# A change to a kernel

A Trainium2 kernel in raw Bass. Each change is traced through the code before it is run; then its result is given, and at the end why.

## The inputs

From the reference program:

~~~python
D_MODEL = 1024
BATCH = 1
SEQ = 512
DEPTH = 2
N_MIXERS = 2
N_SSM_LAYERS = (DEPTH + 1) // 2
N_ATTN_LAYERS = DEPTH // 2
SSM_EXPAND = 2
D_INNER = SSM_EXPAND * D_MODEL
SSM_HEAD_DIM = 64
SSM_HEADS = D_INNER // SSM_HEAD_DIM
SSM_GROUPS = 8
SSM_STATE = 128
SSM_CONV = 4
SSM_CHUNK = 128
SSM_CONV_DIM = D_INNER + 2 * SSM_GROUPS * SSM_STATE
SSM_IN_DIM = 2 * D_INNER + 2 * SSM_GROUPS * SSM_STATE + SSM_HEADS
ATTN_HEAD_DIM = 64
ATTN_HEADS = D_MODEL // (2 * ATTN_HEAD_DIM)
ATTN_V_DIM = 2 * ATTN_HEAD_DIM
Q_BLOCK = 128
D_FF = 2816
FFN_CONV = 3
RMS_EPS = 1e-6
kernel_name = "hybrid_ssd_diffattn_convffn"
_drawn_inputs = setup_inputs
def setup_inputs(seed: int = 0) -> dict:
    key = jax.random.key(seed)
    ks = jax.random.split(key, 24)
    f32 = jnp.float32
    def nrm(k, shape, scale):
        return jax.random.normal(k, shape, f32) * scale
    NS, NA = N_SSM_LAYERS, N_ATTN_LAYERS
    dt0 = jnp.exp(jax.random.uniform(ks[4], (NS, SSM_HEADS), f32, math.log(1e-3), math.log(1e-1)))
    return {
        "x": nrm(ks[0], (BATCH, SEQ, D_MODEL), 1.0),
        "ssm_w_in": nrm(ks[1], (NS, D_MODEL, SSM_IN_DIM), D_MODEL ** -0.5),
        "ssm_conv_w": nrm(ks[2], (NS, SSM_CONV, SSM_CONV_DIM), SSM_CONV ** -0.5),
        "ssm_conv_b": nrm(ks[3], (NS, SSM_CONV_DIM), 0.02),
        "ssm_dt_bias": dt0 + jnp.log(-jnp.expm1(-dt0)),
        "ssm_A_log": jnp.log(jax.random.uniform(ks[5], (NS, SSM_HEADS), f32, 1.0, 16.0)),
        "ssm_D": 1.0 + nrm(ks[6], (NS, SSM_HEADS), 0.1),
        "ssm_norm_g": 1.0 + nrm(ks[7], (NS, D_INNER), 0.1),
        "ssm_w_out": nrm(ks[8], (NS, D_INNER, D_MODEL), D_INNER ** -0.5),
        "attn_w_qkv": nrm(ks[9], (NA, D_MODEL, 3 * D_MODEL), D_MODEL ** -0.5),
        "attn_lambda_q1": nrm(ks[10], (NA, ATTN_HEAD_DIM), 0.1),
        "attn_lambda_k1": nrm(ks[11], (NA, ATTN_HEAD_DIM), 0.1),
        "attn_lambda_q2": nrm(ks[12], (NA, ATTN_HEAD_DIM), 0.1),
        "attn_lambda_k2": nrm(ks[13], (NA, ATTN_HEAD_DIM), 0.1),
        "attn_subln_g": 1.0 + nrm(ks[14], (NA, ATTN_V_DIM), 0.1),
        "attn_w_out": nrm(ks[15], (NA, D_MODEL, D_MODEL), D_MODEL ** -0.5),
        "norm_mix_pre": 1.0 + nrm(ks[16], (DEPTH, D_MODEL), 0.1),
        "norm_mix_post": 1.0 + nrm(ks[17], (DEPTH, D_MODEL), 0.1),
        "norm_ffn_pre": 1.0 + nrm(ks[18], (DEPTH, D_MODEL), 0.1),
        "norm_ffn_post": 1.0 + nrm(ks[19], (DEPTH, D_MODEL), 0.1),
        "ffn_w_up": nrm(ks[20], (DEPTH, D_MODEL, 2 * D_FF), D_MODEL ** -0.5),
        "ffn_conv_w": nrm(ks[21], (DEPTH, FFN_CONV, 2 * D_FF), FFN_CONV ** -0.5),
        "ffn_conv_b": nrm(ks[22], (DEPTH, 2 * D_FF), 0.02),
        "ffn_w_down": nrm(ks[23], (DEPTH, D_FF, D_MODEL), D_FF ** -0.5),
    }
def setup_inputs(seed=0):
    import zlib
    import numpy as np
    out = dict(_drawn_inputs(seed))
    spreads = {}
    factors = {}
    for name, (base, spread) in spreads.items():
        noise = np.random.default_rng([zlib.crc32(name.encode()), seed]).standard_normal(out[name].shape)
        drawn = base * np.exp(spread * noise) if base else spread * noise
        out[name] = __import__('jax').numpy.asarray(drawn.astype(out[name].dtype))
    for name, factor in factors.items():
        out[name] = (out[name] * factor).astype(out[name].dtype)
    return out
~~~

## The kernel

This version passes the check below. Parts that the changes do not touch are left out, as marked.

~~~python
import math
from contextlib import ExitStack, contextmanager
import numpy as np
import concourse.bass as bass
from concourse import mybir
F32 = mybir.dt.float32
F32R = mybir.dt.float32r
ALU = mybir.AluOpType
ACT = mybir.ActivationFunctionType
AX = mybir.AxisListType
P = 128
S = 512
# ... lines 13 to 15 left out
DI = 2 * D
YC = DI // P
NG, HG, HD = 8, 4, 64
HS = NG * HG
SSM_T, FFN_T = 4, 3
NH, DH = 8, 64
DFF = 2816
FC = DFF // P
HU = FC // 2
UW = HU * P
EPS = 1e-6
LINE = 4
LAMBDA_INIT = 0.8 - 0.6 * math.exp(-0.3 * 1)
MASKED = -1e30
NORM0 = 0
SSM0 = NORM0 + 8 * KC
SSMW = 4 * (SSM_T + 1) + 4
FFN0 = SSM0 + NG * SSMW
FFNW = 2 * (FFN_T + 1)
SUBLN = FFN0 + 2 * FC * FFNW
DTB = SUBLN + 1
ALOG = DTB + 1
NPAR = ALOG + 1
class Phase:
    def __init__(self, units, chunks, width, kind, prev):
        self.units, self.chunks, self.width, self.kind, self.prev = units, chunks, width, kind, prev
        self.U0 = prev.U0 + prev.units if prev else 0
        self.Q0 = prev.Q0 + prev.chunks if prev else 0
        self.before = {"in": 0, "out": 0}
        if prev:
            self.before = dict(prev.before)
            self.before[prev.kind] += prev.chunks
def phases():
    made, prev = [], None
    for units, chunks, width, kind in (
            (1 + 6 * NG, 1 + 6 * NG, KC * P, "in"), (2 * KC, KC, KC * P, "out"),
            (2 * FC, 2 * FC, KC * P, "in"), (2 * KC, KC, UW, "out"),
            (3 * NH, 3 * NH, KC * P, "in"), (KC, KC, KC * P, "out"),
            (2 * FC, 2 * FC, KC * P, "in"), (2 * KC, KC, UW, "out")):
        prev = Phase(units, chunks, width, kind, prev)
        made.append(prev)
    return made
class Chain:
    def __init__(self, sem):
        self.sem, self.n, self.dyn = sem, 0, 0
    def __call__(self, ins):
        ins.then_inc(self.sem, 1)
        self.n += 1
    def value(self):
        return self.n + self.dyn
    @contextmanager
    def loop(self, i, start, trips, per):
        first = self.n
        self.dyn = (i - start) * per
        yield
        assert self.n - first == per, (self.n - first, per)
        self.dyn = 0
        self.n = first + per * trips
def trunk(nc, x_in, w_mix, w_sout, w_up0, w_dn0, w_qkv, w_aout, w_up1, w_dn1, params, lam_in, out):
    ctx = ExitStack()
    with ctx:
        MIX, SOUT, UP0, DN0, QKV, AOUT, UP1, DN1 = PH = phases()
        dram_of = dict(zip(PH, (w_mix, w_sout, w_up0, w_dn0, w_qkv, w_aout, w_up1, w_dn1)))
        def sb(name, shape, dt=F32, scope=ctx):
            return scope.enter_context(nc.sbuf_tensor(name, shape, dt))
        def sem(name):
            return ctx.enter_context(nc.semaphore(name))
        x = sb("x", [P, KC, S])
        raw = sb("raw", [P, 2, UW])
        sb("lead_in", [P, 56 + LINE])
        w_hi = sb("w_hi", [P, 2, UW + 4 * LINE], F32R)[:, :, 0:UW]
        w_lo = sb("w_lo", [P, 2, UW + 4 * LINE], F32R)[:, :, 0:UW]
        sb("lead_out", [P, 72 - LINE])
        par = sb("par", [P, NPAR])
        lam_v = sb("lam_v", [P, 4 * DH])
        lam_p = sb("lam_p", [P, 2 * DH])
        lam_s = sb("lam_s", [P, 8])
        gsub = sb("gsub", [P, 1])
        slopes = sb("slopes", [P, NH])
        eps = sb("eps", [P, 1])
        ident = sb("ident", [P, P])
        ones = sb("ones", [P, P])
        mean_col = sb("mean_col", [P, 3])
        root = sb("root", [P, NB])
        spare = sb("spare", [P, 1])
        rcol = sb("rcol", [P, NB])
        rcol_hi, rcol_lo = sb("rcol_hi", [P, NB], F32R), sb("rcol_lo", [P, NB], F32R)
        diag_hi, diag_lo = sb("diag_hi", [P, NB, P], F32R), sb("diag_lo", [P, NB, P], F32R)
        ones_r = sb("ones_r", [P, P], F32R)
        r_pre = sb("r_pre", [P, S])
        ssq = sb("ssq", [P, S])
        sq = sb("sq", [P, 2, S])
        with ExitStack() as lap:
            first_raw = sb("first_raw", [P, 4, KC * P], scope=lap)
        hn_lo = sb("hn_lo", [P, KC, S], F32R)
        with ExitStack() as lap:
            mbuf = sb("mbuf", [P, KC, S], scope=lap)
        hn_hi = sb("hn_hi", [P, KC, S], F32R)
        with ExitStack() as lap:
            sq_all = sb("sq_all", [P, KC, S], scope=lap)
        with ExitStack() as ssm:
            sb("y_lead", [P, 7 * LINE], scope=ssm)
            with ExitStack() as lap:
                ybuf = sb("ybuf", [P, YC, S], scope=lap)
            y_lo = sb("y_lo", [P, YC, S], F32R, scope=ssm)
            with ExitStack() as lap:
                acs_bc = sb("acs_bc", [P, HG, S], scope=lap)
                sb("early_hi", [P, HG, S], scope=lap)
                xc = sb("xc", [P, 2, S], scope=lap)
                bT = sb("bT", [P, S], scope=lap)
                cT = sb("cT", [P, S], scope=lap)
                ug_s = sb("ug_s", [P, SSM_T - 1 + S], scope=lap)
                cv_s = sb("cv_s", [P, S], scope=lap)
                btok = sb("btok", [P, NB, P], scope=lap)
                xdd = sb("xdd", [P, NB, HG, HD], scope=lap)
            y_hi = sb("y_hi", [P, YC, S], F32R, scope=ssm)
            sb("gap", [P, 1024], scope=ssm)
            with ExitStack() as lap:
                d_v = sb("d_v", [HS, S], scope=lap)
                d_e = sb("d_e", [HS, S], scope=lap)
                d_z = sb("d_z", [HS, S], scope=lap)
                t_v, t_w, t_e, t_z, t_p = (sb(n, [P, NB * HS], scope=lap)
                                           for n in ("t_v", "t_w", "t_e", "t_z", "t_p"))
                d_acs = sb("d_acs", [HS, S], scope=lap)
                d_ea = sb("d_ea", [HS, 1], scope=lap)
                last_row = sb("last_row", [P, P], scope=lap)
            xdt = sb("xdt", [P, NB, HG, HD], scope=ssm)
            m_t = sb("m_t", [P, HG, S], scope=ssm)
            cs_t = sb("cs_t", [P, HG, S - P], scope=ssm)
            cbm = sb("cbm", [P, S], scope=ssm)
            prev = sb("prev", [P, NB - 1, HG, HD], scope=ssm)
            pdec = sb("pdec", [P, HG, HD], scope=ssm)
            yt = sb("yt", [P, 2, S], scope=ssm)
            zs = sb("zs", [P, 2, S], scope=ssm)
            tri = sb("tri", [P, P], scope=ssm)
            dt_tok = sb("dt_tok", [P, NB, HS], scope=ssm)
            nacs = sb("nacs", [P, NB, HS], scope=ssm)
            acs_tok = sb("acs_tok", [P, NB, HS], scope=ssm)
            wdec = sb("wdec", [P, NB, HS], scope=ssm)
            acs_g = sb("acs_g", [P, NB, HG], scope=ssm)
            ecs_bc = sb("ecs_bc", [P, HG, S], scope=ssm)
            sb("own_lead", [P, 112 + LINE], scope=ssm)
            own_raw = sb("own_raw", [P, KC * P], scope=ssm)
            own_hi, own_lo = sb("own_hi", [P, KC * P], F32R, scope=ssm), sb("own_lo", [P, KC * P], F32R, scope=ssm)
        with ExitStack() as ffn:
            sb("h_lead", [P, 6 * LINE], scope=ffn)
            h_hi = sb("h_hi", [P, FC, S], F32R, scope=ffn)
            h_lo = sb("h_lo", [P, FC, S], F32R, scope=ffn)
            sb("h_past", [P, 2 * LINE], scope=ffn)
            with ExitStack() as lap:
                ug_f = sb("ug_f", [P, FFN_T - 1 + S], scope=lap)
                cg = sb("cg", [P, S], scope=lap)
                cu = sb("cu", [P, S], scope=lap)
                sg = sb("sg", [P, S], scope=lap)
                hb = sb("hb", [P, S], scope=lap)
            fy_hi, fy_lo = sb("fy_hi", [P, 2, KC * P], F32R, scope=ffn), sb("fy_lo", [P, 2, KC * P], F32R, scope=ffn)
            fx_hi, fx_lo = sb("fx_hi", [P, 2, KC * P], F32R, scope=ffn), sb("fx_lo", [P, 2, KC * P], F32R, scope=ffn)
        with ExitStack() as att:
            sb("o_lead", [P, 5 * LINE], scope=att)
            o_hi = sb("o_hi", [P, NH, S], F32R, scope=att)
            o_lo = sb("o_lo", [P, NH, S], F32R, scope=att)
            qT = sb("qT", [P, 2, S], scope=att)
            kT = sb("kT", [P, 2, S], scope=att)
            vT = sb("vT", [P, 2, S], scope=att)
            vtok = sb("vtok", [P, 2, NB, P], scope=att)
            dist_i = sb("dist_i", [P, S], mybir.dt.int32, scope=att)
            dist = sb("dist", [P, S], scope=att)
            sc = sb("sc", [P, 2, 2, S], scope=att)
            pr = sb("pr", [P, 2, 2, S], scope=att)
            at = sb("at", [P, NB, S], scope=att)
            aT = sb("aT", [P, NB, S], scope=att)
            ob = sb("ob", [P, S], scope=att)
            on = sb("on", [P, S], scope=att)
            sb("o_past", [P, 3 * LINE], scope=att)
            with ExitStack() as lap:
                osq = sb("osq", [P, S], scope=lap)
                nmx = sb("nmx", [P, 2, 2], scope=lap)
                den = sb("den", [P, 2, 2], scope=lap)
                cf = sb("cf", [P, 2, 2], scope=lap)
            ay_hi, ay_lo = sb("ay_hi", [P, 2, KC * P], F32R, scope=att), sb("ay_lo", [P, 2, KC * P], F32R, scope=att)
            ax_hi, ax_lo = sb("ax_hi", [P, 2, KC * P], F32R, scope=att), sb("ax_lo", [P, 2, KC * P], F32R, scope=att)
        bank = [ctx.enter_context(nc.psum_tensor(f"bank{i}", [P, S], F32)) for i in range(2)]
        b_norm = ctx.enter_context(nc.psum_tensor("b_norm", [P, S], F32))
        b_x = ctx.enter_context(nc.psum_tensor("b_x", [P, 2, S], F32))
        b_cb = ctx.enter_context(nc.psum_tensor("b_cb", [P, S], F32))
        b_y = ctx.enter_context(nc.psum_tensor("b_y", [P, 2, S], F32))
        scores_in = (b_x, b_y)
        b_tr, b_pv = b_cb, b_norm
        scratch = nc.dram_tensor("scratch", [2, HS, S], F32).ap()
        par_in, lam_in_s, x_in_s = sem("par_in"), sem("lam_in_s"), [sem(f"x_in{m}") for m in range(KC)]
        raw_in, first_in = [sem("raw_in0"), sem("raw_in1")], [sem(f"first_in{j}") for j in range(4)]
        own_in = sem("own_in")
        acs_out, ecs_out, acs_in, ecs_in = sem("acs_out"), sem("ecs_out"), sem("acs_in"), sem("ecs_in")
        y_sent = sem("y_sent")
        hi_made, lo_made, unit_done = sem("hi_made"), sem("lo_made"), sem("unit_done")
        evac = {"in": sem("evac_in"), "out": sem("evac_out")}
        dve_done = sem("dve_done")
        consts = sem("consts")
        sq_ready, sq_added = sem("sq_ready"), sem("sq_added")
        part_done, part_squared, part_summed = sem("part_done"), sem("part_squared"), sem("part_summed")
        pre_squared, pre_added = sem("pre_squared"), sem("pre_added")
        part_added, part_added_pool = sem("part_added"), sem("part_added_pool")
        stat_ready, root_ready, diag_ready, bc_ready = (
            sem("stat_ready"), sem("root_ready"), sem("diag_ready"), sem("bc_ready"))
        rpre_copied = sem("rpre_copied")
        scaled, x_new = sem("scaled"), sem("x_new")
        hnhi_ready, hnlo_ready = sem("hnhi_ready"), sem("hnlo_ready")
        conv_ready = sem("conv_ready")
        dtv_ready, dtv_back, dt_ready, dt_back = (
            sem("dtv_ready"), sem("dtv_back"), sem("dt_ready"), sem("dt_back"))
        dt_in, dt_exp, al_exp, acs_ready, ecs_ready = (
            sem("dt_in"), sem("dt_exp"), sem("al_exp"), sem("acs_ready"), sem("ecs_ready"))
        dtr_ready, tok_ready, tot_ready, dec_in, dec_exp = (
            sem("dtr_ready"), sem("tok_ready"), sem("tot_ready"), sem("dec_in"), sem("dec_exp"))
        silu_ready = sem("silu_ready")
        trb_ready, trx_ready, cb_ready, st_ready, y_ready = (
            sem("trb_ready"), sem("trx_ready"), sem("cb_ready"), sem("st_ready"), sem("y_ready"))
        btok_ready, skip_ready, col_ready, seg_ready, seg_exp = (
            sem("btok_ready"), sem("skip_ready"), sem("col_ready"), sem("seg_ready"), sem("seg_exp"))
        xw_ready, cbm_ready, prev_ready, m_ready, cs_ready = (
            sem("xw_ready"), sem("cbm_ready"), sem("prev_ready"), sem("m_ready"), sem("cs_ready"))
        y_gated, ysq_ready, ysq_added, y_normed = (
            sem("y_gated"), sem("ysq_ready"), sem("ysq_added"), sem("y_normed"))
        yhi_ready, ylo_ready = sem("yhi_ready"), sem("ylo_ready")
        table_in = sem("table_in")
        gate_ready, hb_ready, hhi_ready, hlo_ready = (
            sem("gate_ready"), sem("hb_ready"), sem("hhi_ready"), sem("hlo_ready"))
        s_ready, s_taken, mx_ready, p_ready, a_ready, tr_ready, tr_copied = (
            sem("s_ready"), sem("s_taken"), sem("mx_ready"), sem("p_ready"),
# ... lines 245 to 254 left out
        for name in order:
            norm_no[name] = n
            n += {"group": NG, "head": NH}.get(name, 2 if name.startswith("post") else 1)
# ... lines 258 to 267 left out
        def halves_of(ph, j, first=False):
            if first and ph in WIDE and j < 4:
                own = ((ax_hi, ax_lo), (ay_hi, ay_lo)) if ph is QKV else ((fx_hi, fx_lo), (fy_hi, fy_lo))
                hi, lo = own[j // 2]
                return hi[:, j % 2, :], lo[:, j % 2, :]
# ... lines 273 to 277 left out
            return w_hi[:, slot, 0:ph.width], w_lo[:, slot, 0:ph.width]
# ... lines 279 to 284 left out
        def up_acc(ph, j, first=False):
# ... lines 286 to 288 left out
        def raw_of(ph, j, first=False):
# ... lines 290 to 329 left out
            raw_landed(act, ph, j, rep)
            if ph is AOUT and first and j in (2, 3):
                act.wait_ge(unit_done, QKV.U0 + 4)
            elif ph is AOUT and first and j in (4, 5):
                act.wait_ge(unit_done, U - 3)
            elif first and ph in WIDE and j < 4:
                act.wait_ge(unit_done, ph.U0 - (2 if j == 3 else 3))
            elif first and ph in WIDE and j in (4, 5):
                act.wait_ge(unit_done, U - 5)
            elif ph is MIX and first and j in (3, 4):
                act.wait_ge(unit_done, 2)
            elif own:
                act.wait_ge(unit_done, MIX.U0 + 3)
            elif not (isinstance(j, int) and U < 3):
                act.wait_ge(unit_done, U - 1)
            nc.scalar.activation(halves_of(ph, j if own else rep, own or first and j < 4)[0], raw_of(ph, rep, first and j < 4),
                                 ACT.Copy).then_inc(hi_made, 1)
        def split_lo(pool, ph, j, rep):
            hi, lo = halves_of(ph, rep, ph is AOUT and isinstance(j, int))
            pool.wait_ge(hi_made, ph.U0 + j + 1)
            nc.gpsimd.tensor_tensor(lo, raw[:, slot_of(ph, rep), 0:ph.width], hi.bitcast(F32),
                                    ALU.subtract).then_inc(lo_made, 1)
        def split_lo_dve(dve, ph, j, rep=None):
            rep = j if rep is None else rep
            first = ph in (MIX, AOUT) + WIDE and isinstance(j, int) and j < 4
            hi, lo = halves_of(ph, rep, first or ph is SOUT and isinstance(j, int) and j == 6)
            dve.wait_ge(hi_made, made_at(ph, j))
            nc.vector.tensor_tensor(lo, raw_of(ph, rep, first), hi.bitcast(F32),
                                    ALU.subtract).then_inc(lo_made, 1)
        def ahead(split, eng, ph, j, rep=None):
            if isinstance(j, int) and j >= ph.units:
                k = PH.index(ph) + 1
                if k < len(PH):
                    split(eng, PH[k], j - ph.units, j - ph.units)
            else:
                split(eng, ph, j, j if rep is None else rep)
        def wait_bank(pe, ph, j):
            pv = ph.prev
            if ph in (DN0, DN1) and isinstance(j, int) and j < 2:
                pe.wait_ge(evac["in"], pv.before["in"] + pv.chunks - 3 + j)
            elif ph is QKV and isinstance(j, int) and j in (4, 5):
                pe.wait_ge(evac["out"], pv.before["out"] + pv.chunks - 5 + j)
            elif isinstance(j, int) and j < 2:
                if pv is not None:
                    pe.wait_ge(evac[pv.kind], pv.before[pv.kind] + pv.chunks - 1 + j)
            else:
                pe.wait_ge(evac[ph.kind], ph.before[ph.kind] + j - 1)
        def wait_up_bank(pe, ph, j):
            pv = ph.prev
            if isinstance(j, int) and j in (4, 5):
                pe.wait_ge(evac["out"], pv.before["out"] + pv.chunks - 5 + j)
            else:
# ... lines 382 to 388 stand in the diff
        def in_unit(pe, ph, j, rep):
            pe.wait_ge(lo_made, ph.U0 + j + 1)
            if ph in (UP0, UP1):
                wait_up_bank(pe, ph, j)
                acc = up_acc(ph, rep)
            else:
                wait_bank(pe, ph, j)
                acc = acc_of(ph, rep)
            for c in range(KC):
                last = product(acc, slot_of(ph, rep), c, hn_hi[:, c, :], hn_lo[:, c, :],
                               c == 0, c == KC - 1)
            last.then_inc(unit_done, 1)
        def norm_stat(squares, mean):
            for b in range(NB):
                last = nc.tensor.matmul(b_norm[:, b:b + 1], squares[:, b * P:(b + 1) * P],
                                        mean_col[:, mean:mean + 1], start=True, stop=True)
            last.then_inc(stat_ready, 1)
        def norm_root(act, n):
            act.wait_ge(stat_ready, n + 1)
            nc.scalar.activation(root[:], b_norm[:, 0:NB], ACT.Sqrt, bias=eps[:]).then_inc(root_ready, 1)
        def norm_diag(dve, n, split=False):
            def on_diagonal(dst, r):
                return nc.vector.tensor_tensor(dst[:], ident[:].unsqueeze(1).to_broadcast([P, NB, P]),
                                               r.unsqueeze(2).to_broadcast([P, NB, P]), ALU.mult)
            dve.wait_ge(root_ready, n + 1)
            if not (isinstance(n, int) and n < 1):
                dve.wait_ge(diag_ready, n)
                dve.wait_ge(bc_ready, n)
            if not split:
                nc.vector.reciprocal(rcol[:], root[:]).then_inc(diag_ready, 1)
                return
            ch(nc.vector.reciprocal(rcol[:], root[:]))
            dve.wait_ge(dve_done, ch.value())
            ch(nc.vector.tensor_copy(rcol_hi[:], rcol[:]))
            dve.wait_ge(dve_done, ch.value())
            ch(nc.vector.tensor_tensor(rcol_lo[:], rcol[:], rcol_hi[:].bitcast(F32), ALU.subtract))
            ch(on_diagonal(diag_hi, rcol_hi[:].bitcast(F32)))
            dve.wait_ge(dve_done, ch.value())
            on_diagonal(diag_lo, rcol_lo[:].bitcast(F32)).then_inc(diag_ready, 1)
        def norm_bcast(pe, n, split=False):
            pe.wait_ge(diag_ready, n + 1)
            if split:
                nc.tensor.matmul(b_norm[:], ones_r[:], diag_hi[:].rearrange("p b t -> p (b t)"),
                                 start=True, stop=False)
                nc.tensor.matmul(b_norm[:], ones_r[:], diag_lo[:].rearrange("p b t -> p (b t)"),
                                 start=False, stop=True).then_inc(bc_ready, 1)
            else:
                for b in range(NB):
                    last = nc.tensor.matmul(b_norm[:, b * P:(b + 1) * P], rcol[:, b:b + 1].to_broadcast([P, P]),
                                            ident[:], start=True, stop=True)
                last.then_inc(bc_ready, 1)
        def square(act, name, m, rep, src):
            if isinstance(m, int) and m < 2:
                if name != "pre0":
                    act.wait_ge(stat_ready, norm_no[f"pre{int(name[4:]) - 1}"] + 1)
# ... lines 444 to 503 left out
        def pair_pe(pe, ph, b, hi, lo, tiles):
            k0 = 0
            pe.wait_ge(evac["out"], ph.before["out"] + 4)
            pe.wait_ge(evac["in"], ph.before["in"])
            if ph is not AOUT:
                k0 = tiles
                for s in range(2):
# ... lines 511 to 513 left out
                    for c in range(tiles):
                        for t in range(2):
                            last = product(part_acc(ph, t, s), slot_of(ph, u), c, hi[:, c, tokens(t)],
                                           lo[:, c, tokens(t)], c == 0, False)
                    last.then_inc(unit_done, 1)
            for t in range(2):
                for s in range(2):
# ... lines 521 to 525 left out
                    for c in range(tiles):
                        k = k0 + c
                        last = product(part_acc(ph, t, s), slot_of(ph, u), c, hi[:, k, tokens(t)], lo[:, k, tokens(t)],
# ... lines 529 to 668 left out
        def boundary_dve(dve, b, nxt=None):
# ... lines 670 to 688 left out
            def lo(t, m):
# ... lines 690 to 709 left out
            for t in range(2):
# ... lines 711 to 713 left out
                for m in range(KC):
                    lo(t, m)
# ... lines 716 to 750 left out
        def out_halves_pe(pe, ph, i, hi, lo, tiles, ready=None, mid=None):
            for q in range(4):
# ... lines 753 to 756 left out
                for c in range(tiles):
# ... lines 758 to 760 left out
                    last = product(acc_of(ph, s), slot_of(ph, q), c, hi[:, k, :], lo[:, k, :],
# ... lines 762 to 767 left out
        def sout_start(pe):
            def part(u, ks):
                m = u % 4
                for k in ks:
                    pe.wait_ge(ylo_ready, Y_ORDER.index(k) + 1)
                    last = product(sout_acc(m), slot_of(SOUT, u), k % KC, y_hi[:, k, :], y_lo[:, k, :],
                                   k == Y_ORDER[0], k == YC - 1, halves_of(SOUT, u, True))
# ... lines 775 to 777 left out
            first, rest, end = Y_ORDER[:KC], range(KC, YC - 2), range(YC - 2, YC)
            begin(0)
            wait_bank(pe, SOUT, 0)
            part(0, first).then_inc(unit_done, 1)
# ... lines 782 to 784 left out
            part(1, first).then_inc(unit_done, 1)
            begin(2)
            pe.wait_ge(cbm_ready, NG)
            part(2, first).then_inc(unit_done, 1)
# ... lines 789 to 791 left out
            part(3, first).then_inc(unit_done, 1)
            begin(4)
            part(4, rest[:2])
            pe.wait_ge(ysq_added, NG)
            norm_stat(yt[:, 0, :], 1)
            part(4, rest[2:])
            begin(5)
            part(5, rest[:2])
            norm_bcast(pe, norm_no["group"] + NG - 1, split=True)
            part(5, rest[2:])
            part(4, end).then_inc(unit_done, 1)
            part(5, end).then_inc(unit_done, 1)
            for u in (6, 7):
                begin(u)
                part(u, range(KC, YC)).then_inc(unit_done, 1)
        def out_chunk_act(act, ph, m, rep, b, units_before):
            act.wait_ge(unit_done, ph.U0 + units_before)
            if ph is SOUT and isinstance(m, int) and m < 4:
                acc = sout_acc(m)
            elif ph is AOUT and isinstance(m, int) and m < 4:
                acc = aout_acc(m)
            else:
                acc = acc_of(ph, rep)
            square(act, f"post{b}", m, rep, acc[:]).then_inc(sq_ready, 1)
            nc.scalar.activation(mbuf[:, m, :], acc[:], ACT.Copy).then_inc(evac["out"], 1)
# ... lines 817 to 879 left out
        def take_unit(dve, ph, j, rep, ug, taps, n_conv, first=False):
# ... lines 881 to 883 left out
            if ph is MIX and isinstance(j, int) and j < 7:
                acc = mix_acc(j)
            else:
                acc = up_acc(ph, rep, first) if ph in (UP0, UP1) else acc_of(ph, rep)[:]
            nc.vector.tensor_tensor(ug[:, taps - 1:taps - 1 + S], acc[:], r_pre[:],
# ... lines 889 to 925 left out
        def turn_pe(pe, g, first=False):
# ... lines 927 to 987 left out
        def segments(act, g, first=False, heads=range(HG)):
# ... lines 989 to 996 left out
            if HG - 1 in heads:
# ... lines 998 to 1002 left out
        def take_btok(act, g, first=False):
# ... lines 1004 to 1007 left out
        def mix_act(act, g, first=False, last=False):
# ... lines 1009 to 1039 left out
            if first:
                segments(act, g, True, range(HG // 2))
# ... lines 1042 to 1064 left out
            if first:
                split_hi(act, MIX, 9, 9)
                segments(act, g, True, range(HG // 2, HG))
# ... lines 1068 to 1079 left out
        def scale_c(eng, g):
# ... lines 1081 to 1084 left out
            eng.tensor_tensor(cs_t[:], cT[:, P:S].unsqueeze(1).to_broadcast([P, HG, S - P]),
                              ecs_bc[:, :, P:S], ALU.mult).then_inc(cs_ready, 1)
        def y_at(k):
            return ybuf[:, k, :]
# ... lines 1089 to 1147 left out
        def prev_dve(dve, g):
            dve.wait_ge(st_ready, g)
            dve.wait_ge(ecs_in, 16 * g)
            def st(c):
                return b_x[:, c // 2, (c % 2) * 2 * P:(c % 2) * 2 * P + 2 * P].rearrange("p (h d) -> p h d", h=HG)
            ch(nc.vector.tensor_copy(prev[:, 0, :, :], st(0)))
            for c in range(1, NB - 1):
                dve.wait_ge(dve_done, ch.value())
                ch(nc.vector.tensor_tensor(
                    pdec[:], prev[:, c - 1, :, :],
                    ecs_bc[:, :, (c + 1) * P - 1:(c + 1) * P].to_broadcast([P, HG, HD]), ALU.mult))
# ... lines 1159 to 1163 left out
        def decay_dve(dve, g):
            dve.wait_ge(seg_exp, g)
            dve.wait_ge(cbm_ready, g)
            nc.vector.tensor_tensor(m_t[:], m_t[:], cbm[:].unsqueeze(1).to_broadcast([P, HG, S]),
                                    ALU.mult).then_inc(m_ready, 1)
        def mix_dve(dve, g, first=False, last=False):
            if not first:
                dve.wait_ge(seg_ready, g)
                nc.vector.tensor_copy(acs_g[:], acs_tok[:, :, bass.ds(HG * g, HG)]).then_inc(col_ready, 1)
# ... lines 1173 to 1183 left out
            if first:
# ... lines 1185 to 1191 left out
                nc.vector.tensor_copy(acs_g[:], acs_tok[:, :, 0:HG]).then_inc(col_ready, 1)
# ... lines 1193 to 1216 left out
            for wgt, dst in ((dt_tok, xdt), (wdec, xdd)):
# ... lines 1218 to 1221 left out
                for half in range(2):
                    ins = nc.vector.tensor_tensor(
                        dst[:, 2 * half:2 * half + 2, :, :],
                        b_x[:, half, :].rearrange("p (c h d) -> p c h d", c=2, h=HG),
                        wgt[:, 2 * half:2 * half + 2, bass.ds(HG * g, HG)].unsqueeze(3).to_broadcast([P, 2, HG, HD]),
# ... lines 1227 to 1244 left out
        Y_ORDER = (4, 5, 6, 7, 0, 1, 2, 3) + tuple(range(YC // 2, YC))
        def y_split_act(act, ks):
            for k in ks:
                nc.scalar.activation(y_hi[:, k, :], y_at(k), ACT.Copy).then_inc(yhi_ready, 1)
        def y_split_dve(dve, ks):
            for k in ks:
                dve.wait_ge(yhi_ready, Y_ORDER.index(k) + 1)
                nc.vector.tensor_tensor(y_lo[:, k, :], y_at(k), y_hi[:, k, :].bitcast(F32),
                                        ALU.subtract).then_inc(ylo_ready, 1)
        def ffn_pe(pe, up, dn, layer):
# ... lines 1255 to 1258 left out
            with pe.Fori(2, FC // 2) as i:
                for r in range(4):
                    in_unit(pe, up, 4 * i + r, r)
            out_halves_pe(pe, dn, 0, h_hi, h_lo, HU, ready=lambda k: pe.wait_ge(hlo_ready, layer * FC + k + 1))
            with pe.Fori(1, END) as i:
                out_halves_pe(pe, dn, i, h_hi, h_lo, HU)
            pair_pe(pe, dn, 4 if dn is DN1 else 2, h_hi, h_lo, HU)
        def ffn_act(act, up, layer):
            def hidden_hi(m):
                act.wait_ge(hb_ready, layer * FC + m + 1)
                nc.scalar.activation(h_hi[:, m, :], hb[:], ACT.Copy).then_inc(hhi_ready, 1)
            def pair(m, rep, before=None, behind=None):
# ... lines 1271 to 1274 left out
                act.wait_ge(conv_ready, 4 * NG + layer * 2 * FC + 2 * m + 1)
                if not (isinstance(m, int) and m == 0 and layer == 0):
                    act.wait_ge(hb_ready, layer * FC + m)
# ... lines 1278 to 1282 left out
            with act.Fori(1, FC // 2 - 1) as i:
                pair(2 * i, 0, 4 * i + 4, 4 * i + 5)
                pair(2 * i + 1, 2, 4 * i + 6, 4 * i + 7)
            pair(FC - 2, 44, 2 * FC, 2 * FC + 1)
            pair(FC - 1, 45, None, 46)
            hidden_hi(FC - 1)
        def ffn_pool(pool, dn):
            pool.wait_ge(lo_made, dn.U0 + 2)
        def ffn_dve(dve, up, layer):
            base = layer * FC
            def hidden_lo(m):
                dve.wait_ge(hhi_ready, base + m + 1)
                nc.vector.tensor_tensor(h_lo[:, m, :], hb[:], h_hi[:, m, :].bitcast(F32),
                                        ALU.subtract).then_inc(hlo_ready, 1)
            def pair(m, rep, gate=None, up_half=None, first=False):
                def lo(j, r):
# ... lines 1299 to 1304 left out
                conv(dve, up, 2 * m, rep, ug_f, FFN_T, w, cg[:], n_conv, mid=lo(gate, rep), first=first)
# ... lines 1306 to 1309 left out
                conv(dve, up, 2 * m + 1, rep + 1, ug_f, FFN_T, w + FFN_T + 1, cu[:], n_conv + 1,
                     mid=lo(up_half, rep + 1), first=first)
# ... lines 1312 to 1321 left out
            with dve.Fori(1, FC // 2 - 1) as i, ch.loop(i, 1, FC // 2 - 2, 4 * (FFN_T - 1)):
                pair(2 * i, 0, 4 * i + 4, 4 * i + 5)
                pair(2 * i + 1, 2, 4 * i + 6, 4 * i + 7)
            pair(FC - 2, 0, 2 * FC, 2 * FC + 1)
            pair(FC - 1, 2, None, 46)
            hidden_lo(FC - 1)
# ... lines 1328 to 1331 left out
        def aout_step(pe, j, c):
            if c == 0:
# ... lines 1334 to 1336 left out
                else:
                    pe.wait_ge(s_taken, 4 * NH - 1)
            pe.wait_ge(olo_ready, c + 1)
            last = product(aout_acc(j), 0, c, o_hi[:, c, :], o_lo[:, c, :], c == 0, c == KC - 1,
# ... lines 1341 to 1343 left out
        def att_pe(pe, h, b):
            proj = not (isinstance(h, int) and h >= NH)
            one = not (isinstance(h, int) and not 1 <= h <= NH)
# ... lines 1347 to 1373 left out
            late = isinstance(h, int) and h == NH + 1
# ... lines 1375 to 1423 left out
        def att_act(act, h, b):
            proj = not (isinstance(h, int) and h >= NH)
            one = not (isinstance(h, int) and not 1 <= h <= NH)
# ... lines 1427 to 1449 left out
            if isinstance(h, int) and h == NH:
# ... lines 1451 to 1456 left out
            if isinstance(h, int) and h == NH:
# ... lines 1458 to 1480 left out
            if two:
                act.wait_ge(on_ready, h - 1)
                nc.scalar.activation(o_hi[:, h - 2, :], on[:], ACT.Copy).then_inc(ohi_ready, 1)
        def att_dve(dve, h, b):
            proj = not (isinstance(h, int) and h >= NH)
            one = not (isinstance(h, int) and not 1 <= h <= NH)
            two = not (isinstance(h, int) and h < 2)
            rep = 3 * b
            def take(j, dst):
# ... lines 1490 to 1492 left out
                acc = first_acc(QKV, u) if first else acc_of(QKV, rep + j)
                if dst is qT:
                    ins = nc.vector.scalar_tensor_tensor(dst[:, b, :], acc[:], DH ** -0.5,
                                                         r_pre[:], ALU.mult, ALU.mult)
                else:
                    ins = nc.vector.tensor_tensor(dst[:, b, :], acc[:], r_pre[:], ALU.mult)
# ... lines 1499 to 1549 left out
            if isinstance(h, int) and h == NH:
# ... lines 1551 to 1557 left out
            if two:
                dve.wait_ge(ohi_ready, h - 1)
                nc.vector.tensor_tensor(o_lo[:, h - 2, :], on[:], o_hi[:, h - 2, :].bitcast(F32),
                                        ALU.subtract).then_inc(olo_ready, 1)
                dve.wait_ge(olo_ready, h - 1)
            if isinstance(h, int) and h == NH - 1:
                dve.wait_ge(lo_made, AOUT.U0 + 1)
                split_lo_dve(dve, AOUT, 1)
            if isinstance(h, int) and h == NH:
                split_lo_dve(dve, AOUT, 3)
        def att_rounds(eng, part, chained=None, plain=2, end=0):
            for h in range(plain):
                part(eng, h, h % 2)
            with eng.Fori(plain // 2, NH // 2 - end // 2) as i:
                if chained is None:
                    part(eng, 2 * i, 0)
                    part(eng, 2 * i + 1, 1)
                else:
                    with ch.loop(i, 1, NH // 2 - 1 - end // 2, chained):
                        part(eng, 2 * i, 0)
                        part(eng, 2 * i + 1, 1)
            for h in range(NH - end, NH):
                part(eng, h, h % 2)
            part(eng, NH, 0)
            part(eng, NH + 1, 1)
        block = ctx.enter_context(nc.Block())
        @block.sync
        def _(sp):
# ... lines 1586 to 1600 left out
            sp.dma_start(acs_bc[:], scratch[0, 0:HG, :].partition_broadcast(P)).then_inc(acs_in, 16)
            load_unit(sp, MIX, 8, 8)
            sp.wait_ge(ecs_out, 16)
            sp.dma_start(ecs_bc[:], scratch[1, 0:HG, :].partition_broadcast(P)).then_inc(ecs_in, 16)
            load_unit(sp, MIX, 9, 9)
            def group(g):
                for c in range(6):
                    if c == 5:
                        sp.wait_ge(prev_ready, g)
                        sp.wait_ge(cs_ready, g)
                        rows = scratch[1, bass.ds(HG * g, HG), :]
                        sp.dma_start(ecs_bc[:], rows.partition_broadcast(P)).then_inc(ecs_in, 16)
                    if not (isinstance(g, int) and c < 3):
                        load_unit(sp, MIX, 1 + 6 * g + c, 1 + c)
                    if c == 1:
                        sp.wait_ge(seg_ready, g)
                        rows = scratch[0, bass.ds(HG * g, HG), :]
                        sp.dma_start(acs_bc[:], rows.partition_broadcast(P)).then_inc(acs_in, 16)
# ... lines 1619 to 1638 left out
        def _(pool):
# ... lines 1640 to 1654 left out
            for h in range(NH):
                const(nc.gpsimd.memset(slopes[:, h:h + 1], 2.0 ** (-8.0 * (h + 1) / NH)))
# ... lines 1657 to 1674 left out
            def att_pool(eng, h, b):
                for j in range(3):
                    if not (isinstance(h, int) and (h >= NH or h == 0 or h == NH - 1 and j == 2)):
# ... lines 1678 to 1685 left out
        def _(act):
# ... lines 1687 to 1696 left out
            y_split_act(act, range(YC // 2, YC - 4))
            split_hi(act, SOUT, 2, 2)
            act.wait_ge(st_ready, NG)
            act.wait_ge(y_normed, YC - 2)
            y_split_act(act, range(YC - 4, YC - 2))
# ... lines 1702 to 1707 left out
            for k in range(YC - 2, YC):
# ... lines 1709 to 1718 left out
        def _(dve):
# ... lines 1720 to 1735 left out
            split_lo_dve(dve, SOUT, 2)
            decay_dve(dve, NG)
            y_split_dve(dve, range(YC // 2, YC - 6))
            split_lo_dve(dve, SOUT, 3)
            y_split_dve(dve, range(YC - 6, YC - 2))
            split_lo_dve(dve, SOUT, 4)
            y_gate_dve(dve, NG)
            split_lo_dve(dve, SOUT, 5)
            norm_diag(dve, norm_no["group"] + NG - 1, split=True)
            split_lo_dve(dve, SOUT, 6)
            y_norm_dve(dve, NG)
            y_split_dve(dve, range(YC - 2, YC))
            out_phase_dve(dve, SOUT, 1, UP0, first=7)
            ffn_dve(dve, UP0, 0)
            dve.wait_ge(lam_in_s, 16)
            ch(nc.vector.tensor_tensor(lam_p[:], lam_v[:, 0:2 * DH], lam_v[:, 2 * DH:4 * DH], ALU.mult))
            dve.wait_ge(dve_done, ch.value())
            nc.vector.tensor_reduce(lam_s[:, 0:2], lam_p[:].rearrange("p (a d) -> p a d", a=2), AX.X,
                                    ALU.add).then_inc(lam_dots, 1)
            ch(nc.vector.tensor_scalar(gsub[:], par[:, SUBLN:SUBLN + 1], 1.0 - LAMBDA_INIT, None, ALU.mult))
            out_phase_dve(dve, DN0, 2, QKV, first=3)
            att_rounds(dve, att_dve, chained=ATT_CHAIN, end=2)
            out_phase_dve(dve, AOUT, 3, UP1, first=4)
            ffn_dve(dve, UP1, 1)
            out_phase_dve(dve, DN1, 4, first=3)
        @block.tensor
        def _(pe):
            pe.wait_ge(consts, N_CONST)
            boundary_pe(pe, 0, MIX)
            first_mix_pe(pe)
            mix_pe(pe, 1, begun=True)
            with pe.Fori(2, NG) as g:
                mix_pe(pe, g)
            sout_start(pe)
            out_halves_pe(pe, SOUT, 2, y_hi, y_lo, KC)
            pair_pe(pe, SOUT, 1, y_hi, y_lo, KC)
            boundary_pe(pe, 1, UP0)
            ffn_pe(pe, UP0, DN0, 0)
            boundary_pe(pe, 2, QKV)
            att_rounds(pe, att_pe, plain=4)
            for j, c in ((0, 7), (1, 7), (2, 6), (2, 7), (3, 6), (3, 7)):
                aout_step(pe, j, c)
            for j in (4, 5):
                pe.wait_ge(lo_made, AOUT.U0 + j + 1)
                pe.wait_ge(evac["out"], AOUT.before["out"] + j - 3)
                for c in range(KC):
                    last = product(acc_of(AOUT, j), slot_of(AOUT, j), c, o_hi[:, c, :], o_lo[:, c, :],
                                   c == 0, c == KC - 1)
                last.then_inc(unit_done, 1)
            pair_pe(pe, AOUT, 3, o_hi, o_lo, KC)
            boundary_pe(pe, 3, UP1)
# ... lines 1787 to 1793 stand in the diff
    return np.stack([_tiles(w, (2 * i + s) * P, h * k, (h + 1) * k)
                     for i in range(KC // 2) for h in range(2) for s in range(2)])
def _halves_of_four(w):
    k = w.shape[0] // 2
    tiles = {(m, h): _tiles(w, m * P, h * k, (h + 1) * k) for m in range(KC) for h in range(2)}
    order = [(m, h) for h in range(2) for m in range(4)]
    order += [(2 * i + s, h) for i in range(2, KC // 2) for h in range(2) for s in range(2)]
    return np.stack([tiles[o] for o in order])
def _by_chunk(v):
    return v.reshape(-1, P).T
def _pack(a):
    par = np.zeros((P, NPAR), np.float32)
    for layer in range(2):
        for kind, name in enumerate(("norm_mix_pre", "norm_mix_post", "norm_ffn_pre", "norm_ffn_post")):
            c = NORM0 + (layer * 4 + kind) * KC
            par[:, c:c + KC] = _by_chunk(a[name][layer])
    cw, cb, d, ng = a["ssm_conv_w"][0], a["ssm_conv_b"][0], a["ssm_D"][0], a["ssm_norm_g"][0]
    for g in range(NG):
        c = SSM0 + g * SSMW
        for f in (2 * g * P, (2 * g + 1) * P, DI + g * P, DI + NG * P + g * P):
            par[:, c:c + SSM_T] = cw[:, f:f + P].T
            par[:, c + SSM_T] = cb[f:f + P]
            c += SSM_T + 1
        for jj in range(2):
            par[0:HD, c + jj] = d[HG * g + 2 * jj]
            par[HD:P, c + jj] = d[HG * g + 2 * jj + 1]
        par[:, c + 2:c + 4] = _by_chunk(ng[2 * g * P:2 * (g + 1) * P])
    for layer in range(2):
        cw, cb = a["ffn_conv_w"][layer], a["ffn_conv_b"][layer]
        for m in range(FC):
            for s, f in enumerate((m * P, DFF + m * P)):
                c = FFN0 + (layer * FC + m) * FFNW + s * (FFN_T + 1)
                par[:, c:c + FFN_T] = cw[:, f:f + P].T
                par[:, c + FFN_T] = cb[f:f + P]
    par[:, SUBLN] = a["attn_subln_g"][0]
    par[0:HS, DTB] = a["ssm_dt_bias"][0]
    par[0:HS, ALOG] = a["ssm_A_log"][0]
    return par
def kernel(**inputs):
    from concourse import bacc
    from concourse.bass_utils import run_bass_kernel_spmd
    a = {k: np.asarray(v) for k, v in inputs.items()}
    w = a["ssm_w_in"][0]
    dt_cols = np.zeros((D, P), np.float32)
    dt_cols[:, 0:HS] = w[:, 2 * DI + 2 * NG * P:]
    mix = [_tiles(dt_cols, 0)]
    for g in range(NG):
        for c in (DI + 2 * g * P, DI + (2 * g + 1) * P, 2 * DI + g * P, 2 * DI + NG * P + g * P,
                  2 * g * P, (2 * g + 1) * P):
            mix.append(_tiles(w, c))
    qkv, wo = a["attn_w_qkv"][0], a["attn_w_out"][0]
    arrays = {
# ... lines 1846 to 1848 left out
        "w_up0": np.stack([_tiles(a["ffn_w_up"][0], s * DFF + m * P) for m in range(FC) for s in range(2)]),
        "w_dn0": _halves(a["ffn_w_down"][0]),
        "w_qkv": np.stack([_tiles(qkv, c * D + h * P) for h in range(NH) for c in range(3)]),
        "w_aout": np.stack([_tiles(wo, m * P) for m in range(KC)]),
        "w_up1": np.stack([_tiles(a["ffn_w_up"][1], s * DFF + m * P) for m in range(FC) for s in range(2)]),
# ... lines 1854 to 1865 left out
~~~

## The check

Each version is built for the chip and then run in the instruction-level simulator with its race detector on. The run must end, and the outputs must be finite and agree with the reference within bounds. A version can fail by a data race, a semaphore race, a deadlock, NaN or inf, wrong values, a read of memory that it has not written, or a refusal by the build. The simulator fills memory that was never written with NaN and refuses most reads of bytes that still belong to an earlier tile.

## Change 1, to the kernel above

~~~diff
--- before.py
+++ after.py
@@ -382,7 +382,7 @@
                 pe.wait_ge(evac["in"], ph.before["in"] + j - 3)
         def product(acc, slot, c, hi, lo, first, last, weights=None):
             wh, wl = weights or (w_hi[:, slot, :], w_lo[:, slot, :])
-            wh, wl = wh[:, c * P:(c + 1) * P], wl[:, c * P:(c + 1) * P]
+            wh, wl = wh[:, c * P:(c + 1) * P][:, ::-1], wl[:, c * P:(c + 1) * P][:, ::-1]
             nc.tensor.matmul(acc[:], wh, hi, start=first, stop=False)
             nc.tensor.matmul(acc[:], wh, lo, start=False, stop=False)
             return nc.tensor.matmul(acc[:], wl, hi, start=False, stop=last)
@@ -1787,7 +1787,7 @@
             ffn_pe(pe, UP1, DN1, 1)
             boundary_pe(pe, 4)
 def _tiles(w, cols, k0=0, k1=None):
-    part = w[k0:k1, cols:cols + P]
+    part = w[k0:k1, cols:cols + P][:, ::-1]
     return part.reshape(-1, P, P).transpose(1, 0, 2).reshape(P, -1)
 def _halves(w):
     k = w.shape[0] // 2
~~~

### Trace

1. Hunk 1, in `product`: the two stationary operands `wh` and `wl`, each a `[128, 128]` F32R slice of the split weights, gain `[:, ::-1]`. The three matmuls, their `acc`, moving operands and start/stop flags stay. Hunk 2, in `_tiles` on the host: the 128-column slice `part` gains `[:, ::-1]` before its reshape. No semaphore, buffer, bank or tile size is touched.

2. The host array first. For `w_up0`, `w` is `[1024, 5632]`, so `part` is `[1024, 128]` with column j holding original column `cols + 127 - j`. `reshape(-1, P, P)` gives `[8, 128, 128]` = (c, p, j), and `transpose(1, 0, 2).reshape(P, -1)` puts element (p, c·128 + j) equal to `w[c·128 + p, cols + 127 - j]`. Rows are not reversed, so K order is kept. A negative-stride numpy view reshapes by copying, and `np.stack` makes a new contiguous array.

3. Next the device read. For c = 0 the operand visits elements 127 down to 0 of the slot row; for c = 4, 639 down to 512; for c = 7, 1023 down to 896. Position m reads j = 127 - m, which holds original column `cols + m`. The two reversals cancel, and PSUM partition m again receives output channel m.

4. Do the K-halved projections still cancel? `_halves` calls `_tiles(w, ..., h * k, (h + 1) * k)`. For the down weights k = 1408, so 11 tiles are formed and c runs 0 to 10; the last read covers 1407 down to 1280, inside `UW` = 1408. `_halves_of_four` only reorders whole tiles. The reversal stays within each 128-column block, so both hold.

5. The dt unit is less symmetrical: `dt_cols` has data in columns 0..31 and zeros after. The host now stores the data at j = 96..127. The reversed stationary read returns columns 0..31 to positions 0..31, so partitions 0..31 still hold the heads that `par[0:HS, DTB]` expects. The printed `in_unit` uses `product`. The body of `first_mix_pe` is left out, so its call cannot be confirmed here.

6. Could a stage between load and matmul depend on column order? `split_hi` copies `raw_of` into `halves_of(...)[0]`, and `split_lo_dve` and `split_lo` subtract element for element at the same positions. High and low parts therefore carry the same reversal, and both `wh` and `wl` undo it. Bytes written per unit are the same.

7. Is there a consumer of weights that bypasses `product`, or a weight not built by `_tiles`? Printed users, namely `in_unit`, `pair_pe`, `out_halves_pe`, `sout_start` with `halves_of(SOUT, u, True)`, `aout_step` and the AOUT loop, all call `product`, and alternate buffers enter through `weights` before the reversal. Printed arrays `w_up0`, `w_dn0`, `w_qkv`, `w_aout`, `w_up1` and the `mix` list use `_tiles`. The array lines for `w_sout` and `w_dn1` are left out. Other printed matmuls use `mean_col`, `ones_r` and `rcol`, none made from `_tiles`.

8. Is a step of -1 legal on a stationary operand? The partition dimension keeps one row per step; only the later, free dimension turns negative. The Trainium skill, page "TensorE: Matmul & The Clock Gate", gives fast weight load a column step range from -1,023 to 1,024, which treats descending columns as an expressible weight pattern. That range is for non-fp32 fast loads, so it supports the form without settling F32R. Start addresses remain 4-byte aligned: element c·128 + 127 lies on a word boundary.

9. Does the slicing form itself build? `[:, ::-1]` on a 128-wide access pattern must become start 127, step -1, count 128. Indexing is described as NumPy-like and patterns as [step, count] pairs; a negative slice is not shown elsewhere in the printed code. This remains the unproved point, with H as its failure.

10. Ordering: the footprint of each read is the same 128 elements, so `lo_made` and `hi_made` waits cover the same bytes, and slot reuse behind `unit_done` is unchanged. Accumulation groups have the same first and last flags, and each output sum has the same terms in the same order.

11. The change is algebraically an identity with unchanged synchronization. The riskiest access is the reversed F32R `wl` and `wh` read; the line closing its values is `part = w[k0:k1, cols:cols + P][:, ::-1]`. The forecast is a pass, with a build refusal of the negative step as the main remaining risk.

Verdict before the run: it passes the check (chance of passing: 70 in 100).

### Result

The version was refused by the build.

~~~text
AssertionError: matmul: the stationary operand (lhsT) lowers to [[2848, 128], [-1, 128]], whose free dimension has a negative step; the compiler back end reads the stationary operand back to front, so lhsT cannot be reversed (the compiler back end: "RHS AP cannot have negative stride")
  line 1764, in _: boundary_pe(pe, 0, MIX)
  line 552, in boundary_pe: chunk(j, c)
  line 547, in chunk: return product(acc_of(nxt, j), slot_of(nxt, j), c, hn_hi[:, c, :], hn_lo[:, c, :],
  line 386, in product: nc.tensor.matmul(acc[:], wh, hi, start=first, stop=False)
~~~

## Trying a fix

The build refuses the first `nc.tensor.matmul(acc[:], wh, hi, ...)` in `product`, reached from `boundary_pe(pe, 0, MIX)`. The slice itself lowered, to [[2848, 128], [-1, 128]]: the row is 2 * (1408 + 16) = 2848 elements, and -1 is the free step that `[:, ::-1]` gives `wh`. A stationary operand may not have it; `wl` repeats the slip. Restoring ascending reads alone would leave the columns that `_tiles` stores backwards reversed across PSUM partitions. A repair must therefore undo the host order before the weights reach the array. The splits are that place: `split_hi`, `split_lo` and `split_lo_dve` all read the raw weights, on engines other than TensorE. Reading raw backwards within each 128-column block leaves both halves in ascending order, and the reversed storage stays.

~~~diff
--- before.py
+++ after.py
@@ -343,10 +343,14 @@
             elif not (isinstance(j, int) and U < 3):
                 act.wait_ge(unit_done, U - 1)
-            nc.scalar.activation(halves_of(ph, j if own else rep, own or first and j < 4)[0], raw_of(ph, rep, first and j < 4),
+            nc.scalar.activation(by_tile(halves_of(ph, j if own else rep, own or first and j < 4)[0]),
+                                 by_tile(raw_of(ph, rep, first and j < 4))[:, :, ::-1],
                                  ACT.Copy).then_inc(hi_made, 1)
+        def by_tile(ap):
+            return ap.rearrange("p (c t) -> p c t", t=P)
         def split_lo(pool, ph, j, rep):
             hi, lo = halves_of(ph, rep, ph is AOUT and isinstance(j, int))
             pool.wait_ge(hi_made, ph.U0 + j + 1)
-            nc.gpsimd.tensor_tensor(lo, raw[:, slot_of(ph, rep), 0:ph.width], hi.bitcast(F32),
+            nc.gpsimd.tensor_tensor(by_tile(lo), by_tile(raw[:, slot_of(ph, rep), 0:ph.width])[:, :, ::-1],
+                                    by_tile(hi.bitcast(F32)),
                                     ALU.subtract).then_inc(lo_made, 1)
         def split_lo_dve(dve, ph, j, rep=None):
@@ -355,5 +359,6 @@
             hi, lo = halves_of(ph, rep, first or ph is SOUT and isinstance(j, int) and j == 6)
             dve.wait_ge(hi_made, made_at(ph, j))
-            nc.vector.tensor_tensor(lo, raw_of(ph, rep, first), hi.bitcast(F32),
+            nc.vector.tensor_tensor(by_tile(lo), by_tile(raw_of(ph, rep, first))[:, :, ::-1],
+                                    by_tile(hi.bitcast(F32)),
                                     ALU.subtract).then_inc(lo_made, 1)
         def ahead(split, eng, ph, j, rep=None):
@@ -383,5 +388,5 @@
         def product(acc, slot, c, hi, lo, first, last, weights=None):
             wh, wl = weights or (w_hi[:, slot, :], w_lo[:, slot, :])
-            wh, wl = wh[:, c * P:(c + 1) * P][:, ::-1], wl[:, c * P:(c + 1) * P][:, ::-1]
+            wh, wl = wh[:, c * P:(c + 1) * P], wl[:, c * P:(c + 1) * P]
             nc.tensor.matmul(acc[:], wh, hi, start=first, stop=False)
             nc.tensor.matmul(acc[:], wh, lo, start=False, stop=False)
~~~

Every matmul operand ascends again, while each split reads the raw block from element 127 down to 0, so PSUM partition m receives channel m. Widths 1024 and 1408 divide by 128, and the same bytes are read and written behind the same waits. The new risks are a refusal of the negative inner step on ScalarE, VectorE or GpSimd, and a split in a left-out line that does not pass through these helpers. Both look smaller than the chance of a pass. Chance of passing: 82 in 100.

The patched version passed the check.

The run confirms that forward stationary operands build and that reading raw weights backwards in the three splits gives correct values, though not on a chip. The patch cures the fault and keeps the reversed storage from `_tiles`; it gives up the reversed read in `product`. No wait is added. The three changed splits were run together, so none is proven alone. The try says that a repair must undo the host order before the weights reach the array. That holds only while `_tiles` keeps its reversal; taking the reversal out of `_tiles` together with the one in `product` would restore the kernel from before the change, which passes.

## Why change 1 failed

The rule comes from the message: the stationary operand of a matmul may not have a negative step in its free dimension, because the compiler back end already reads that operand back to front. The refusal concerns the operand's form and never reaches values, so a matching host reversal cannot excuse it. Before the change, `wh[:, c * P:(c + 1) * P]` and its `wl` twin ascended, which met the rule.

On a chip. The build refuses this version, so no program exists and nothing reaches a chip.

The trace in hindsight. Step 8 went wrong. It asked whether a step of -1 is legal on a stationary operand and answered from the constraint range of fast weight load, although it noted that the range is for non-fp32 loads and "supports the form without settling F32R". A condition for one fast path was taken as support for legality on another. Step 9 then placed the remaining risk in whether the slice builds; the slice did build, and the matmul refused it. Step 11 still forecast a pass.

The printed code shows that `wh` stands in the `lhsT` place and that its new free step is -1. That made the role of the operand the question to settle.

Steps 3, 4 and 5 hold: the two reversals cancel in each 128-column block. The patched version relies on the same arithmetic, with the second reversal moved to the splits. One sentence of step 2 is loose: the first reshape only splits the row axis and needs no copy; the second reshape, after the transpose, makes it, for forward columns too. The stored values are as step 2 gives them.

To carry over. When a change reverses a matmul operand, check first which operand it is: the message refuses a negative free-dimension step on the stationary one, while the same reversal passed as a source read in the splits that prepare it. That the reversal cancels in the arithmetic does not make the operand legal.
